# A change to a kernel

A Trainium2 kernel in Tile for eight cores. Each change is traced through the code before it is run; then its result is given, and at the end why.

## The inputs

From the reference program:

~~~python
D_MODEL = 2048
BATCH = 1
SEQ = 512
DEPTH = 1
DEC_BATCH = 1
DEC_SEQ = 256
PAST_LEN = 128
MIX_WIDTH = D_MODEL
ATTN_HEAD_DIM = 128
ATTN_WIDTH = MIX_WIDTH // 2
ATTN_HEADS = ATTN_WIDTH // ATTN_HEAD_DIM
DILATED_PATTERNS = ((128, 1), (512, 4), (2048, 16))
ATTN_BLOCK = 64
DN_KEY_DIM = 128
DN_VAL_DIM = 128
DN_VAL_WIDTH = MIX_WIDTH - ATTN_WIDTH
DN_HEADS = DN_VAL_WIDTH // DN_VAL_DIM
DN_KEY_WIDTH = DN_HEADS * DN_KEY_DIM
DN_CONV_CH = 2 * DN_KEY_WIDTH + DN_VAL_WIDTH
CONV_WIDTH = 5
CHUNK = 64
N_DIR = 2
PROJ_SIZES = (ATTN_WIDTH, ATTN_WIDTH, ATTN_WIDTH, ATTN_WIDTH,
              DN_KEY_WIDTH, DN_KEY_WIDTH, DN_VAL_WIDTH, DN_VAL_WIDTH,
              N_DIR * DN_HEADS, N_DIR * DN_HEADS)
PROJ_WIDTH = sum(PROJ_SIZES)
NORM_EPS = 1e-6
NEG_BIG = -1e30
kernel_name = 'hybrid_dilated_attn_gated_deltanet_encoder'
_drawn_inputs = setup_float32
def setup_float32(seed: int = 0) -> dict:
    key = jax.random.key(0)
    ks = jax.random.split(key, 11)
    f32 = jnp.float32
    x_prompt = jax.random.normal(ks[0], (BATCH, SEQ, D_MODEL), f32)
    x_sample = jax.random.normal(ks[1], (DEC_BATCH, DEC_SEQ, D_MODEL), f32)
    norm_in_gain = 1.0 + 0.02 * jax.random.normal(ks[2], (DEPTH, D_MODEL), f32)
    w_in = jax.random.normal(ks[3], (DEPTH, D_MODEL, PROJ_WIDTH), f32) * (D_MODEL ** -0.5)
    conv_w = jax.random.normal(ks[4], (DEPTH, CONV_WIDTH, DN_CONV_CH), f32) * (CONV_WIDTH ** -0.5)
    a_log = jnp.log(jax.random.uniform(ks[5], (DEPTH, N_DIR, DN_HEADS), f32, minval=1.0, maxval=16.0))
    dt = jnp.exp(jax.random.uniform(ks[6], (DEPTH, N_DIR, DN_HEADS), f32,
                                    minval=float(np.log(1e-3)), maxval=float(np.log(1e-1))))
    dt_bias = dt + jnp.log(-jnp.expm1(-dt))
    delta_norm_gain = 1.0 + 0.02 * jax.random.normal(ks[7], (DEPTH, DN_VAL_DIM), f32)
    w_out = jax.random.normal(ks[8], (DEPTH, MIX_WIDTH, D_MODEL), f32) * (MIX_WIDTH ** -0.5)
    final_norm_gain = 1.0 + 0.02 * jax.random.normal(ks[9], (D_MODEL,), f32)
    return {'x_prompt': x_prompt, 'x_sample': x_sample, 'norm_in_gain': norm_in_gain, 'w_in': w_in,
            'conv_w': conv_w, 'a_log': a_log, 'dt_bias': dt_bias, 'delta_norm_gain': delta_norm_gain,
            'w_out': w_out, 'final_norm_gain': final_norm_gain}
def setup_float32(seed=0):
    import zlib
    import numpy as np
    out = dict(_drawn_inputs(seed))
    spreads = {}
    factors = {'norm_in_gain': 4.217, 'delta_norm_gain': 6.963, 'final_norm_gain': 2.786}
    for name, (base, spread) in spreads.items():
        noise = np.random.default_rng([zlib.crc32(name.encode()), seed]).standard_normal(out[name].shape)
        drawn = base * np.exp(spread * noise) if base else spread * noise
        out[name] = jnp.asarray(drawn.astype(out[name].dtype))
    for name, factor in factors.items():
        out[name] = (out[name] * factor).astype(out[name].dtype)
    return out
def setup_inputs():
    return {k: jnp.asarray(v).astype(jnp.bfloat16) for k, v in setup_float32(0).items()}
~~~

## The kernel

This version passes the check below.

~~~python
import math
import numpy as np
import concourse.bass as bass
from concourse import mybir
BF = mybir.dt.bfloat16
F32 = mybir.dt.float32
ALU = mybir.AluOpType
ACT = mybir.ActivationFunctionType
D = 2048
KT = 16
NT = 6
NINST = 12
BIG = 1e30
def input_shard_spec():
    return {}
def _np_bf16(a):
    import ml_dtypes
    return np.ascontiguousarray(a).astype(ml_dtypes.bfloat16)
def _bias_strips():
    p = np.arange(128)[:, None]
    f = np.arange(896)[None, :]
    d = np.abs(f - 384 - p)
    c = (d <= 64).astype(np.float64) + ((d % 4 == 0) & (d <= 256)) + ((d % 16 == 0) & (d <= 1024))
    strips = []
    for h in range(8):
        slope = 2.0 ** (-(h + 1))
        v = np.where(c > 0, -slope * d + np.log(np.maximum(c, 1)), -BIG) * math.sqrt(128.0)
        strips.append(v)
    return np.stack(strips).astype(np.float32)
def _merge_masks():
    p = np.arange(128)[:, None]
    f = np.arange(128)[None, :]
    out = np.zeros((2, 7, 128, 128))
    for li, b in enumerate([1, 2, 4, 8, 16, 32, 64]):
        same = (p // (2 * b)) == (f // (2 * b))
        plow = (p // b) % 2
        flow = (f // b) % 2
        out[0, li] = same & (plow == 1) & (flow == 0)
        out[1, li] = same & (plow == 0) & (flow == 1)
    return out
def kernel(tc, ins, outs):
    nc = tc.nc
    pid = nc.partition_id()
    V, S, G, PE = nc.vector, nc.scalar, nc.gpsimd, nc.tensor
    p = np.arange(128)[:, None]
    f = np.arange(128)[None, :]
    strips_d = nc.inline_tensor(_bias_strips(), name="c_strips")
    f32c = np.zeros((128, 2, 128), np.float32)
    f32c[:, 0] = np.where(p <= f, 0, -BIG)
    f32c[:, 1] = np.where(p >= f, 0, -BIG)
    f32c_d = nc.inline_tensor(f32c, name="c_f32")
    mm = _merge_masks()
    bfc = np.zeros((128, 7, 128))
    bfc[:, 0] = p == f
    bfc[:, 1] = 1.0
    bfc[:, 2] = p <= f
    bfc[:, 3] = p >= f
    bfc[:, 4] = (p // 32) == (f // 32)
    bfc[:, 5] = mm[1, 5]
    bfc[:, 6] = mm[0, 5]
    bfc_d = nc.inline_tensor(_np_bf16(bfc), name="c_bf")
    ident_d = nc.inline_tensor(_np_bf16(np.eye(128)), name="c_id")
    cmp_c = np.zeros((128, 11, 32))
    cmp_c[:, 0] = (p % 32) == f[:, :32]
    for d in range(2):
        for li in range(5):
            full = mm[d, li]
            for q in range(4):
                blk = full[q * 32:(q + 1) * 32, q * 32:(q + 1) * 32]
                cmp_c[q * 32:(q + 1) * 32, 1 + d * 5 + li] = blk.T if li == 0 else -blk
    cmp_d = nc.inline_tensor(_np_bf16(cmp_c), name="c_cmp")
    x_p, x_s, w_in, conv_w = ins["x_prompt"], ins["x_sample"], ins["w_in"], ins["conv_w"]
    w_out = ins["w_out"]
    def xrows(t):
        return x_p[0, t * 128:(t + 1) * 128, :] if t < 4 else x_s[0, (t - 4) * 128:(t - 3) * 128, :]
    ctx = []
    def pool(**kw):
        cm = tc.tile_pool(**kw)
        ctx.append(cm)
        return cm.__enter__()
    C = pool(name="const", bufs=1)
    X = pool(name="xw", bufs=1)
    R3 = pool(name="rot", bufs=6)
    psA = pool(name="psA", bufs=2, space=bass.MemoryType.PSUM)
    psB = pool(name="psB", bufs=3, space=bass.MemoryType.PSUM)
    psC = pool(name="psC", bufs=3, space=bass.MemoryType.PSUM)
    def bank(dtype=F32, pl=None):
        pl = pl or psB
        n = 512 if dtype == F32 else 1024
        return pl.tile([128, n], dtype, name="bk")
    wblk = {}
    G_AQ, G_AK, G_AV, G_AG, G_DQ, G_DK, G_DV, G_DG = range(8)
    SLOT = {G_DG: 0, G_AG: 4096, G_DK: 8192, G_DQ: 12288, G_DV: 16384, G_AK: 20480, G_AQ: 24576, G_AV: 28672}
    def load_w(g, q=nc.sync):
        w = X.tile([128, KT, 128], BF, name=f"w{g}", offset=SLOT[g])
        q.dma_start(out=w[:], in_=w_in[0, :, bass.ds(pid * 128 + g * 1024, 128)].rearrange("(k p) c -> p k c", p=128))
        wblk[g] = w
    def gain_w(g, eng, parts):
        n = KT // parts
        for k0 in range(0, KT, n):
            eng.tensor_tensor(wblk[g][:, k0:k0 + n, :], wblk[g][:, k0:k0 + n, :],
                              gcols[:, k0:k0 + n].unsqueeze(2).broadcast_to([128, n, 128]), op=ALU.mult)
    xT = C.tile([128, KT, 768], BF, name="xT", tag="big")
    PAIRS = ((512, x_s, 0), (0, x_p, 0), (256, x_p, 256))
    def load_xT(pi, k0=0, nk=KT):
        lo, src, r0 = PAIRS[pi]
        nc.sync.dma_start_transpose(out=xT[:, k0:k0 + nk, lo:lo + 256], in_=src[0, r0:r0 + 256, k0 * 128:(k0 + nk) * 128])
    idt = C.tile([128, 128], BF, name="idt")
    nc.sync.dma_start(out=idt[:], in_=ident_d[:, :])
    ident = idt[:]
    rows_t = C.tile([32, 128], BF, name="rows")
    nc.sync.dma_start(out=rows_t[0:16, :], in_=ins["norm_in_gain"][0, :].rearrange("(k c) -> k c", c=128))
    load_xT(0, 0, 8)
    load_w(G_DK, nc.scalar)
    load_xT(0, 8, 8)
    load_xT(1)
    wab = C.tile([128, KT, 32], BF, name="wab")
    nc.scalar.dma_start(out=wab[:], in_=w_in[0, :, 8192:8224].rearrange("(k p) c -> p k c", p=128))
    for g in range(3):
        nc.scalar.dma_start(out=rows_t[16 + g * 5:21 + g * 5, :], in_=conv_w[0, :, bass.ds(pid * 128 + g * 1024, 128)])
    nc.scalar.dma_start(out=rows_t[31:32, :], in_=ins["delta_norm_gain"][:, :])
    load_xT(2)
    load_w(G_DV)
    bfc_t = C.tile([128, 7, 128], BF, name="bfc")
    nc.sync.dma_start(out=bfc_t[:], in_=bfc_d[:, :, :])
    al_t = C.tile([128, 2, 8], BF, name="al")
    nc.sync.dma_start(out=al_t[:], in_=ins["a_log"][0:1, :, :].broadcast_to([128, 2, 8]))
    dt_t = C.tile([128, 2, 8], BF, name="dt")
    nc.sync.dma_start(out=dt_t[:], in_=ins["dt_bias"][0:1, :, :].broadcast_to([128, 2, 8]))
    f32c_t = C.tile([128, 2, 128], F32, name="f32c")
    nc.sync.dma_start(out=f32c_t[:], in_=f32c_d[:, :, :])
    load_w(G_DQ)
    cmp_t = C.tile([128, 11, 32], BF, name="cmp")
    nc.sync.dma_start(out=cmp_t[:], in_=cmp_d[:, :, :])
    for g in (G_AK, G_AQ, G_AV):
        load_w(g)
    strip = C.tile([128, 896], F32, name="strip")
    nc.sync.dma_start(out=strip[:], in_=strips_d[bass.ds(pid, 1), :, :].rearrange("o p f -> p (o f)"))
    for g in (G_AG, G_DG):
        load_w(g)
    xres = C.tile([128, NT, 256], BF, name="xres")
    nc.sync.dma_start(out=xres[:, 0:4, :], in_=x_p[0, :, bass.ds(pid * 256, 256)].rearrange("(t p) c -> p t c", p=128))
    nc.sync.dma_start(out=xres[:, 4:6, :], in_=x_s[0, :, bass.ds(pid * 256, 256)].rearrange("(t p) c -> p t c", p=128))
    fgain = C.tile([128, 256], BF, name="fgain")
    nc.sync.dma_start(out=fgain[:], in_=ins["final_norm_gain"][bass.ds(pid * 256, 256)].unsqueeze(0).broadcast_to([128, 256]))
    wo = X.tile([128, KT, 256], BF, name="wo", offset=8192)
    nc.sync.dma_start(out=wo[:], in_=w_out[0, :, bass.ds(pid * 256, 256)].rearrange("(k p) c -> p k c", p=128))
    pw = C.tile([128, 1], F32, name="pw")
    G.memset(pw[:], -0.5)
    ones_t = C.tile([128, 1], BF, name="ones_t")
    G.memset(ones_t[:], 1.0)
    Ze = C.tile([128, NINST, 128], BF, name="Ze")
    Xe = C.tile([128, NINST, 128], BF, name="Xe")
    Ye = C.tile([128, NINST, 128], BF, name="Ye")
    G.memset(Ze[:], 0.0)
    G.memset(Xe[:], 0.0)
    G.memset(Ye[:], 0.0)
    def rsqrt_cols(out, in_, n):
        G.tensor_tensor(out, in_, pw[:].broadcast_to([128, n]), op=ALU.pow)
    def flat(ap):
        return ap.rearrange("p a b -> p (a b)")
    def hilo(col, n):
        hl = R3.tile([128, 2, n], BF, name=f"hl{n}")
        V.tensor_copy(hl[:, 0, :], col)
        V.tensor_tensor(hl[:, 1, :], col, hl[:, 0, :], op=ALU.subtract)
        return hl
    def row_bcast(ps, col, n):
        hl = hilo(col, n)
        for i in range(n):
            for h in range(2):
                PE.matmul(ps[:, i * 128:(i + 1) * 128], lhsT=hl[:, h, i:i + 1].broadcast_to([128, 128]), rhs=ident,
                          start=(h == 0), stop=(h == 1))
    last_act = {}
    def act_after(inst, *keys):
        for k in keys:
            for prev in last_act.get(k, []):
                tc.add_manual_dep(inst.ins, prev.ins.name,
                                  mybir.DependencyInfo(mybir.DependencyClass.NoSync, mybir.DependencyReason.DATA),
                                  reason="table order")
        return inst
    def act_mark(key, inst):
        last_act.setdefault(key, []).append(inst)
        return inst
    rstd = C.tile([128, NT], F32, name="rstd")
    rowb = C.tile([128, 768], F32, name="rowb")
    cols = C.tile([128, 32], F32, name="cols")
    gcols = cols[:, 0:16]
    wb = psA.tile([128, 512], F32, name="bk")
    for i in range(22):
        PE.matmul(wb[:], lhsT=Ze[:, 0, :], rhs=Ze[:, 0:4, :].rearrange("p a b -> p (a b)"), start=True, stop=True)
    bkc = bank(BF)
    PE.transpose(bkc[:, 0:16], rows_t[0:16, :], ident[0:16, 0:16])
    V.tensor_copy(cols[:, 0:16], bkc[:, 0:16])
    gain_w(G_DK, V, 2)
    sqx = {}
    def ssq_square(pi):
        lo = PAIRS[pi][0]
        for kh in range(2):
            sq = R3.tile([128, 8, 256], BF, name="sqx", tag="r4")
            xs = xT[:, kh * 8:(kh + 1) * 8, lo:lo + 256]
            if kh:
                V.tensor_tensor(sq[:], xs, xs, op=ALU.mult)
            else:
                S.activation(sq[:], xs, ACT.Square)
            sqx[(pi, kh)] = sq
    def ssq_mm(pi):
        t0 = PAIRS[pi][0] // 128
        bs = bank(F32, psC)
        for ti in range(2):
            for k in range(KT):
                PE.matmul(bs[:, ti:ti + 1], lhsT=sqx[(pi, k // 8)][:, k % 8, ti * 128:(ti + 1) * 128], rhs=ones_t[:],
                          start=(k == 0), stop=(k == KT - 1))
        ms = R3.tile([128, 2], F32, name="ms")
        V.tensor_scalar(ms[:], bs[:, 0:2], 1.0 / D, 1e-6, op0=ALU.mult, op1=ALU.add)
        rsqrt_cols(rstd[:, t0:t0 + 2], ms[:], 2)
    def rowb_mm(pi):
        lo = PAIRS[pi][0]
        br = bank(F32, psC)
        row_bcast(br, rstd[:, lo // 128:lo // 128 + 2], 2)
        S.copy(rowb[:, lo:lo + 256], br[:, 0:256])
    WIDE = ((512, 256), (0, 512))
    def project(g, evac, order=WIDE):
        for lo, n in order:
            b = bank(F32, psA)
            for k in range(KT):
                PE.matmul(b[:, 0:n], lhsT=wblk[g][:, k, :], rhs=xT[:, k, lo:lo + n], start=(k == 0), stop=(k == KT - 1))
            evac(b[:, 0:n], lo, n)
    PADW = 512 + 4 + 256 + 4
    conv2 = {}
    cin = {}
    def conv_proj(gi, g, order=WIDE, defer=False):
        buf = C.tile([128, PADW], BF, name=f"cin{gi}")
        cin[gi] = buf
        G.memset(buf[:, 0:2], 0.0)
        G.memset(buf[:, 514:518], 0.0)
        G.memset(buf[:, 774:776], 0.0)
        def ev(ps, lo, n):
            off = 518 if lo == 512 else 2 + lo
            V.tensor_tensor(buf[:, off:off + n], ps, rowb[:, lo:lo + n], op=ALU.mult)
        for o in order:
            held = []
            project(g, lambda ps, lo, n: held.append((ps, lo, n)), (o,))
            if defer:
                yield
            ev(*held[0])
            yield
    def conv_act(gi, lo, n, *after, pl=None):
        if gi not in conv2:
            conv2[gi] = C.tile([128, 768], BF, name=f"cv{gi}")
        o, buf = conv2[gi], cin[gi]
        off = 0 if lo == 0 else 516
        b = bank(F32, pl)
        for tap in range(5):
            PE.matmul(b[:, 0:n], lhsT=diag[:, gi * 5 + tap, :], rhs=buf[:, off + tap:off + tap + n],
                      start=(tap == 0), stop=(tap == 4))
        th = R3.tile([128, 512], F32, name="th", tag="r4")
        act_mark(f"tanh{gi}", act_after(S.activation(th[:, 0:n], b[:, 0:n], ACT.Tanh, scale=0.5), *after))
        V.scalar_tensor_tensor(o[:, lo:lo + n], th[:, 0:n], 1.0, b[:, 0:n], op0=ALU.add, op1=ALU.mult)
    wsel = C.tile([128, KT, 4], BF, name="wsel")
    ab = C.tile([128, NT, 4], F32, name="ab")
    babs = bank(F32, psB)
    def ab_pair(t0):
        for t in (t0, t0 + 1):
            for k in range(KT):
                PE.matmul(babs[:, t * 4:(t + 1) * 4], lhsT=xT[:, k, t * 128:(t + 1) * 128], rhs=wsel[:, k, :],
                          start=(k == 0), stop=(k == KT - 1))
    kproj = conv_proj(1, G_DK, ((512, 256), (0, 256), (256, 256)), True)
    V.tensor_copy(wsel[:], wab[:, :, bass.ds(pid, 25)][:, :, 0:25:8])
    V.tensor_tensor(wsel[:], wsel[:], gcols.unsqueeze(2).broadcast_to([128, KT, 4]), op=ALU.mult)
    for pi in range(3):
        ssq_square(pi)
    def warm(n):
        for _ in range(n):
            PE.matmul(wb[:], lhsT=Ze[:, 0, :], rhs=Ze[:, 0:4, :].rearrange("p a b -> p (a b)"), start=True, stop=True)
    man = tc.manual_schedule(engines={mybir.EngineType.PE})
    man.__enter__()
    next(kproj)
    ssq_mm(0)
    warm(4)
    rowb_mm(0)
    next(kproj)
    next(kproj)
    ssq_mm(1)
    bkc2 = bank(BF)
    PE.transpose(bkc2[:, 0:32], rows_t[:, :], ident[0:32, 0:32])
    V.tensor_copy(cols[:, 16:32], bkc2[:, 16:32])
    ab_pair(4)
    ab_pair(0)
    rowb_mm(1)
    next(kproj)
    next(kproj)
    ssq_mm(2)
    ab_pair(2)
    dngain = C.tile([128, 1], F32, name="dngain")
    V.tensor_scalar(dngain[:], cols[:, 31:32], 0.5, None, op0=ALU.mult)
    diag = C.tile([128, 15, 128], BF, name="diag", tag="d4")
    for j in (5, 6, 7, 8, 9):
        V.tensor_scalar(diag[:, j, :], ident, cols[:, 16 + j:17 + j], None, op0=ALU.mult)
    rowb_mm(2)
    next(kproj)
    for j in (10, 11, 12, 13, 14, 0, 1, 2, 3, 4):
        V.tensor_scalar(diag[:, j, :], ident, cols[:, 16 + j:17 + j], None, op0=ALU.mult)
    for g in (G_DV, G_DQ, G_AK, G_AQ, G_AV, G_AG, G_DG):
        gain_w(g, G, 4)
    aqT = C.tile([128, 768], BF, name="aqT")
    akT = C.tile([128, 768], BF, name="akT")
    vtok = C.tile([128, NT, 128], BF, name="vtok")
    sdg = C.tile([128, 768], BF, name="sdg")
    sag = C.tile([128, 768], BF, name="sag")
    mixA = C.tile([128, 768], BF, name="mixA")
    mixD = C.tile([128, 768], BF, name="mixD")
    finished = set()
    def row_ev(dst):
        return lambda ps, lo, n: V.tensor_tensor(dst[:, lo:lo + n], ps, rowb[:, lo:lo + n], op=ALU.mult)
    def cin_ev(gi):
        buf = C.tile([128, PADW], BF, name=f"cin{gi}")
        cin[gi] = buf
        G.memset(buf[:, 0:2], 0.0)
        G.memset(buf[:, 514:518], 0.0)
        G.memset(buf[:, 774:776], 0.0)
        def ev(ps, lo, n):
            off = 518 if lo == 512 else 2 + lo
            V.tensor_tensor(buf[:, off:off + n], ps, rowb[:, lo:lo + n], op=ALU.mult)
        return ev
    def gate_ev(dst):
        def ev(ps, lo, n):
            gp = R3.tile([128, 512], F32, name="gp", tag="r4")
            V.tensor_tensor(gp[:, 0:n], ps, rowb[:, lo:lo + n], op=ALU.mult)
            th = R3.tile([128, 512], F32, name="th", tag="r4")
            act_after(S.activation(th[:, 0:n], gp[:, 0:n], ACT.Tanh, scale=0.5), "ln")
            V.scalar_tensor_tensor(dst[:, lo:lo + n], th[:, 0:n], 1.0, gp[:, 0:n], op0=ALU.add, op1=ALU.mult)
        return ev
    def background():
        for g, ev in ((G_DV, cin_ev(2)), (G_DQ, cin_ev(0)), (G_AK, row_ev(akT)), (G_AQ, row_ev(aqT)), (G_AV, None),
                      (G_AG, gate_ev(sag)), (G_DG, gate_ev(sdg))):
            if ev is None:
                for t0, n in ((4, 2), (0, 4)):
                    b = bank(F32, psA)
                    for i in range(n):
                        for k in range(KT):
                            PE.matmul(b[:, i * 128:(i + 1) * 128], lhsT=xT[:, k, (t0 + i) * 128:(t0 + i + 1) * 128],
                                      rhs=wblk[g][:, k, :], start=(k == 0), stop=(k == KT - 1))
                            yield 0.066
                    for i in range(n):
                        S.activation(vtok[:, t0 + i, :], b[:, i * 128:(i + 1) * 128], ACT.Copy, scale=rstd[:, t0 + i:t0 + i + 1])
            else:
                for lo, n in WIDE:
                    b = bank(F32, psA)
                    for k in range(KT):
                        PE.matmul(b[:, 0:n], lhsT=wblk[g][:, k, :], rhs=xT[:, k, lo:lo + n], start=(k == 0), stop=(k == KT - 1))
                        if k < KT - 1:
                            yield n / 1950.0
                    ev(b[:, 0:n], lo, n)
                    yield n / 1950.0
            finished.add(g)
    bg = background()
    side_box = [None, None, 0.0]
    side_done = set()
    def side_step():
        side_box[2] = 0.0
        side_box[1] = next(side_box[0], "end")
    def side_ready():
        return side_box[0] is not None and side_box[1] != "end" and (side_box[1] is None or side_box[1] in finished)
    def fill(us):
        while us > 0:
            if side_ready() and side_box[2] >= 1.2:
                side_step()
                us -= 0.3
                continue
            c = next(bg, None)
            if c is None:
                if not side_ready():
                    return
                side_step()
                us -= 0.6
                continue
            us -= c
            side_box[2] += c
    def need(tag):
        while tag not in side_done:
            if side_ready():
                side_step()
                if tag not in side_done:
                    fill(0.5)
            else:
                if next(bg, None) is None:
                    raise RuntimeError(tag)
    knT = C.tile([128, 768], BF, name="knT")
    for lo, n in WIDE:
        conv_act(1, lo, n)
    fill(0.5)
    kbr = {}
    V.tensor_tensor(ab[:], babs[:, 0:NT * 4].rearrange("p (t c) -> p t c", c=4),
                    rstd[:].unsqueeze(2).broadcast_to([128, NT, 4]), op=ALU.mult)
    abv = ab[:].rearrange("p t c -> p c t")
    z = C.tile([128, 4, NT], F32, name="z")
    alc = C.tile([128, 2], F32, name="alc")
    V.tensor_copy(alc[:], al_t[:, :, bass.ds(pid, 1)].rearrange("p a b -> p (a b)"))
    dtc = C.tile([128, 2], F32, name="dtc")
    V.tensor_copy(dtc[:], dt_t[:, :, bass.ds(pid, 1)].rearrange("p a b -> p (a b)"))
    V.tensor_scalar(z[:, 0:2, :], abv[:, 0:2, :], -1.0, None, op0=ALU.mult)
    V.tensor_tensor(z[:, 2:4, :], abv[:, 2:4, :], dtc[:].unsqueeze(2).broadcast_to([128, 2, NT]), op=ALU.add)
    nz = C.tile([128, 4, NT], F32, name="nz")
    V.tensor_scalar(nz[:], z[:], -1.0, None, op0=ALU.mult)
    V.tensor_tensor(nz[:], nz[:], z[:], op=ALU.min)
    act_mark("preln", S.activation(nz[:], nz[:], ACT.Exp))
    act_mark("preln", S.activation(alc[:], alc[:], ACT.Exp))
    i_ln = S.activation(nz[:], nz[:], ACT.Ln, bias=1.0)
    act_mark("ln", act_after(i_ln, "preln", "tanh1"))
    V.scalar_tensor_tensor(z[:], z[:], 0.0, nz[:], op0=ALU.max, op1=ALU.add)
    V.tensor_scalar(alc[:], alc[:], -1.0, None, op0=ALU.mult)
    gg = C.tile([128, 2, NT], F32, name="gg")
    V.tensor_tensor(gg[:], z[:, 2:4, :], alc[:].unsqueeze(2).broadcast_to([128, 2, NT]), op=ALU.mult)
    ghl = C.tile([128, 2, 2, NT], BF, name="ghl")
    V.tensor_copy(ghl[:, 0], gg[:])
    V.tensor_tensor(ghl[:, 1], gg[:], ghl[:, 0], op=ALU.subtract)
    def knorm_ssq(lo, n):
        nt = n // 128
        sqk = R3.tile([128, 512], BF, name="sqk", tag="r2")
        S.activation(sqk[:, 0:n], conv2[1][:, lo:lo + n], ACT.Square)
        bq = bank()
        for i in range(nt):
            PE.matmul(bq[:, i:i + 1], lhsT=sqk[:, i * 128:(i + 1) * 128], rhs=ones_t[:], start=True, stop=True)
        kn = R3.tile([128, 4], F32, name="kn")
        V.tensor_scalar(kn[:, 0:nt], bq[:, 0:nt], 4e-6, None, op0=ALU.add)
        kr = R3.tile([128, 4], F32, name="kr")
        rsqrt_cols(kr[:, 0:nt], kn[:, 0:nt], nt)
        kbr[lo] = kr
    def knorm_apply(lo, n):
        br = bank()
        row_bcast(br, kbr[lo][:, 0:n // 128], n // 128)
        V.tensor_tensor(knT[:, lo:lo + n], conv2[1][:, lo:lo + n], br[:, 0:n], op=ALU.mult)
    gccol = C.tile([128, 2, NT], F32, name="gccol")
    gcb = C.tile([128, 2, NT], F32, name="gcb")
    gcrow = C.tile([128, 2, NT, 128], F32, name="gcrow")
    ET = C.tile([128, 2, NT, 128], BF, name="ET", tag="et3")
    def decay(d):
        lm = bfc_t[:, 2 + d, :]
        b = bank()
        for h in range(2):
            PE.matmul(b[:, 0:NT], lhsT=lm, rhs=ghl[:, h, d, :], start=(h == 0), stop=(h == 1))
        V.tensor_copy(gccol[:, d, :], b[:, 0:NT])
        V.tensor_tensor(gcb[:, d, :], gccol[:, d, :], z[:, d, :], op=ALU.add)
        for t0, n in ((4, 2), (0, 4)):
            b = bank()
            for i in range(n):
                for h in range(2):
                    PE.matmul(b[:, i * 128:(i + 1) * 128], lhsT=ghl[:, h, d, t0 + i:t0 + i + 1].broadcast_to([128, 128]),
                              rhs=lm, start=(h == 0), stop=(h == 1))
            S.copy(gcrow[:, d, t0:t0 + n, :].rearrange("p a b -> p (a b)"), b[:, 0:n * 128])
        ex = R3.tile([128, NT, 128], F32, name="ex", tag="r4")
        for t in (4, 5, 0, 1, 2, 3):
            V.scalar_tensor_tensor(ex[:, t, :], gcrow[:, d, t, :], gcb[:, d, t:t + 1], f32c_t[:, d, :],
                                   op0=ALU.subtract, op1=ALU.add)
        act_after(S.activation(ET[:, d], ex[:], ACT.Exp), "ln")
    knorm_ssq(512, 256)
    fill(0.5)
    knorm_ssq(0, 512)
    fill(0.5)
    decay(0)
    knorm_apply(512, 256)
    knorm_apply(0, 512)
    decay(1)
    fill(0.8)
    M = C.tile([128, 2, NT, 128], BF, name="M", tag="a3")
    for t0, n in ((4, 2), (0, 4)):
        bkk = bank()
        for i in range(n):
            sl = slice((t0 + i) * 128, (t0 + i + 1) * 128)
            PE.matmul(bkk[:, i * 128:(i + 1) * 128], lhsT=knT[:, sl], rhs=knT[:, sl], start=True, stop=True)
        for d in range(2):
            V.tensor_tensor(M[:, d, t0:t0 + n, :], ET[:, d, t0:t0 + n, :],
                            bkk[:, 0:n * 128].rearrange("p (a b) -> p a b", b=128), op=ALU.mult)
    Mv = M[:].rearrange("p d t f -> p (d t) f")
    Mb = C.tile([128, NINST, 128], BF, name="Mb", tag="mbu")
    M32 = C.tile([128, NINST, 128], BF, name="M32", tag="m32")
    egc = C.tile([128, 2, NT], F32, name="egc")
    kdec = C.tile([128, 2, NT], F32, name="kdec")
    egl = C.tile([128, 2, NT], F32, name="egl")
    ktok = C.tile([128, NT, 128], BF, name="ktok")
    dvtok = C.tile([128, NT, 128], BF, name="dvtok")
    def to_tok(src, dst, scale, pl=None):
        b = bank(BF, pl)
        for t in range(NT):
            PE.transpose(b[:, t * 128:(t + 1) * 128], src[:, t * 128:(t + 1) * 128], ident)
        S.activation(dst[:].rearrange("p a b -> p (a b)"), b[:, 0:768], ACT.Copy, scale=scale)
    runs = ((0, 5, 1), (1, 4, 1), (0, 1, 3), (1, 0, 3))
    def inst(d, t):
        return d * 6 + t
    kg = C.tile([128, NINST, 128], BF, name="kg")
    Kd = C.tile([128, NINST, 128], BF, name="Kd")
    def kd_kg():
        act_after(S.activation(egc[:], gccol[:], ACT.Exp), "ln")
        gl = C.tile([128, 2, NT], F32, name="gl")
        V.tensor_copy(gl[:, 0, :], gcrow[:, 0, :, 127])
        V.tensor_copy(gl[:, 1, :], gcrow[:, 1, :, 0])
        V.tensor_tensor(kdec[:], gl[:], gcb[:], op=ALU.subtract)
        act_after(S.activation(kdec[:], kdec[:], ACT.Exp), "ln")
        act_after(S.activation(egl[:], gl[:], ACT.Exp), "ln")
        for d, t0, n in runs:
            for t in range(t0, t0 + n):
                S.activation(kg[:, inst(d, t), :], ktok[:, t, :], ACT.Copy, scale=egc[:, d, t:t + 1])
        for d, ts in ((0, (4, 0, 1, 2)), (1, (5, 1, 2, 3))):
            for t in ts:
                V.tensor_scalar(Kd[:, inst(d, t), :], ktok[:, t, :], kdec[:, d, t:t + 1], None, op0=ALU.mult)
    cqk = {}
    sqq = C.tile([128, 768], BF, name="sqq")
    qrow = C.tile([128, 2, NT, 128], BF, name="qrow", tag="q3")
    qe = C.tile([128, 2, 768], BF, name="qe")
    inT = C.tile([128, 2, NT, 128], BF, name="inT")
    def side():
        yield G_DV
        for lo, n in WIDE:
            conv_act(2, lo, n, "ln", pl=psC)
            yield None
        to_tok(conv2[2], dvtok, 0.5, psC)
        side_done.add("v")
        yield G_DQ
        for lo, n in WIDE:
            conv_act(0, lo, n, "ln", pl=psC)
            yield None
        q2 = conv2[0]
        act_after(S.activation(qrow[:], gcrow[:], ACT.Exp), "ln")
        for t0, n in ((4, 2), (0, 4)):
            bqk = bank(F32, psC)
            for i in range(n):
                sl = slice((t0 + i) * 128, (t0 + i + 1) * 128)
                PE.matmul(bqk[:, i * 128:(i + 1) * 128], lhsT=knT[:, sl], rhs=q2[:, sl], start=True, stop=True)
            for d in range(2):
                V.tensor_tensor(inT[:, d, t0:t0 + n, :], ET[:, d, t0:t0 + n, :],
                                bqk[:, 0:n * 128].rearrange("p (a b) -> p a b", b=128), op=ALU.mult)
            yield None
        S.activation(sqq[:], q2[:], ACT.Square, scale=0.128)
        for d in range(2):
            V.tensor_tensor(qe[:, d, :], q2[:], qrow[:, d].rearrange("p a b -> p (a b)"), op=ALU.mult)
        side_done.add("q")
        yield G_AQ
        for sq_ in SEQS:
            for _ in softmax(*sq_):
                yield None
        side_done.add("sm")
        yield G_AG
        for sq_ in SEQS:
            attn_out(*sq_)
            yield None
        side_done.add("attn")
    SEQS = (((4, 5), 512, 256), ((0, 1, 2, 3), 0, 512))
    PTs = {}
    def softmax(tiles, base, slen):
        nk = slen // 128
        PT = C.tile([128, nk, slen], BF, name=f"PT{base}", tag=("d4" if base == 0 else "PT1"))
        PTs[base] = PT
        held = {}
        def front(qi):
            t = tiles[qi]
            b = bank(F32, psC)
            PE.matmul(b[:, 0:slen], lhsT=aqT[:, t * 128:(t + 1) * 128], rhs=akT[:, base:base + slen], start=True, stop=True)
            s = R3.tile([128, 512], F32, name="s", tag="r4")
            mx = R3.tile([128, 1], F32, name="mx")
            off = 384 - 128 * qi
            V.tensor_tensor_reduce(out=s[:, 0:slen], in0=b[:, 0:slen], in1=strip[:, off:off + slen], op0=ALU.add, op1=ALU.max,
                                   scale=128.0 ** -0.5, scalar=-3e38, accum_out=mx[:])
            V.tensor_scalar(mx[:], mx[:], -1.0, None, op0=ALU.mult)
            pr = R3.tile([128, 512], BF, name="pr", tag="r2")
            l = R3.tile([128, 1], F32, name="l")
            act_after(S.activation(pr[:, 0:slen], s[:, 0:slen], ACT.Exp, bias=mx[:], accum_out=l[:]), "ln")
            V.reciprocal(l[:], l[:])
            V.tensor_scalar(pr[:, 0:slen], pr[:, 0:slen], l[:], 0.5, op0=ALU.mult, op1=ALU.mult)
            held[qi] = pr
        def back(qi):
            b = bank(BF, psC)
            for kt in range(nk):
                PE.transpose(b[:, kt * 128:(kt + 1) * 128], held[qi][:, kt * 128:(kt + 1) * 128], ident)
            S.copy(PT[:, :, qi * 128:(qi + 1) * 128], b[:, 0:slen].rearrange("p (a b) -> p a b", b=128))
        for qi in range(len(tiles) + 1):
            if qi < len(tiles):
                front(qi)
                yield
            if qi:
                back(qi - 1)
                yield
    def attn_out(tiles, base, slen):
        nk = slen // 128
        b = bank()
        for kt in range(nk):
            PE.matmul(b[:, 0:slen], lhsT=vtok[:, tiles[kt], :], rhs=PTs[base][:, kt, :], start=(kt == 0), stop=(kt == nk - 1))
        V.tensor_tensor(mixA[:, base:base + slen], b[:, 0:slen], sag[:, base:base + slen], op=ALU.mult)
    def q32(q):
        return slice(q * 32, (q + 1) * 32)
    def vtrans(dst, src):
        V.transpose(flat(dst[:]), flat(src[:]))
    def expand(dst, src, plan):
        for q, ds_, on_act in plan:
            (S.copy if on_act else V.tensor_copy)(dst[q32(q), ds_, q32(q)], src[q32(q), ds_, :])
    ALLI = slice(0, NINST)
    FULLPLAN = ((0, ALLI, False), (1, ALLI, True), (2, ALLI, False), (3, ALLI, False))
    mc = C.tile([128, NINST, 32], BF, name="mc")
    for q in range(4):
        ps = q32(q)
        V.tensor_tensor(mc[ps].rearrange("p (d t) f -> p d t f", d=2), M[ps, :, :, q32(q)],
                        cmp_t[ps, 1:11:5, :].unsqueeze(2).broadcast_to([32, 2, 6, 32]), op=ALU.mult)
    Zc = C.tile([128, NINST, 32], BF, name="Zc0")
    Xc = C.tile([128, NINST, 32], BF, name="Xc0")
    V.tensor_tensor(Zc[:], cmp_t[:, 0:1, :].broadcast_to([128, NINST, 32]), mc[:], op=ALU.subtract)
    for d in range(2):
        (G if d else V).tensor_tensor(Mb[:, d * 6:(d + 1) * 6, :], Mv[:, d * 6:(d + 1) * 6, :],
                                      bfc_t[:, 4:5, :].broadcast_to([128, 6, 128]), op=ALU.mult)
    vtrans(Xc, Zc)
    expand(Ze, Zc, FULLPLAN)
    for d in range(2):
        G.tensor_tensor(M32[:, d * 6:(d + 1) * 6, :], Mv[:, d * 6:(d + 1) * 6, :],
                        bfc_t[:, 5 + d:6 + d, :].broadcast_to([128, 6, 128]), op=ALU.mult)
    side_box[0] = side()
    side_step()
    fill(4.5)
    for li in range(1, 5):
        if li == 1:
            to_tok(knT, ktok, 1.0)
        if li == 2:
            kd_kg()
        b = bank()
        for i in range(NINST):
            PE.matmul(b[:, i * 32:(i + 1) * 32], lhsT=Mb[:, i, :], rhs=Xc[:, i, :], start=True, stop=True)
        fill(0.7)
        Yc = R3.tile([128, NINST, 32], BF, name="Yc", tag="r2")
        V.tensor_tensor(Yc[:].rearrange("p (d t) f -> p d t f", d=2), b[:, 0:384].rearrange("p (d t f) -> p d t f", d=2, f=32),
                        cmp_t[:, 1 + li:7 + li:5, :].unsqueeze(2).broadcast_to([128, 2, 6, 32]), op=ALU.mult)
        b2 = bank()
        PE.matmul(b2[:, 0:384], lhsT=ident, rhs=flat(Xc[:]), start=True, stop=False)
        for i in range(NINST):
            PE.matmul(b2[:, i * 32:(i + 1) * 32], lhsT=Ze[:, i, :], rhs=Yc[:, i, :], start=False, stop=(i == NINST - 1))
        Xn = C.tile([128, NINST, 32], BF, name=f"Xc{li}")
        S.copy(flat(Xn[:]), b2[:, 0:384])
        Xc = Xn
        Zc = C.tile([128, NINST, 32], BF, name=f"Zc{li}")
        vtrans(Zc, Xc)
        expand(Ze, Zc, FULLPLAN)
        fill(1.8)
    DI = (slice(0, 6), slice(6, 12))
    expand(Xe, Xc, ((0, DI[0], True), (1, DI[0], False), (2, DI[1], True), (3, DI[1], False)))
    HI32 = (((1, 0), (3, 2)), ((0, 1), (2, 3)))
    b = bank()
    for i in range(NINST):
        PE.matmul(b[:, i * 32:(i + 1) * 32], lhsT=M32[:, i, :], rhs=Xc[:, i, :], start=True, stop=True)
    bv = b[:, 0:384].rearrange("p (i f) -> p i f", f=32)
    Yc = R3.tile([128, NINST, 32], BF, name="Yc", tag="r2")
    V.tensor_copy(flat(Yc[:]), b[:, 0:384])
    for d in range(2):
        for j, (hi, lo) in enumerate(HI32[d]):
            (V.tensor_copy if j else S.copy)(Ye[q32(hi), DI[d], q32(lo)], bv[q32(hi), DI[d], :])
    fill(0.8)
    b2 = bank()
    b3 = bank()
    for i in range(NINST):
        PE.matmul(b2[:, i * 32:(i + 1) * 32], lhsT=Ze[:, i, :], rhs=Yc[:, i, :], start=True, stop=True)
    for i in range(NINST):
        PE.matmul(b3[:, i * 32:(i + 1) * 32], lhsT=Ye[:, i, :], rhs=Zc[:, i, :], start=True, stop=True)
    b2v = b2[:, 0:384].rearrange("p (i f) -> p i f", f=32)
    b3v = b3[:, 0:384].rearrange("p (i f) -> p i f", f=32)
    for d in range(2):
        hi, lo = HI32[d][d]
        V.tensor_scalar(Xe[q32(hi), DI[d], q32(lo)], b2v[q32(hi), DI[d], :], -1.0, None, op0=ALU.mult)
    for d in range(2):
        for j, (hi, lo) in enumerate(HI32[d]):
            dst, src = Ze[q32(lo), DI[d], q32(hi)], b3v[q32(lo), DI[d], :]
            if j:
                V.tensor_scalar(dst, src, -1.0, None, op0=ALU.mult)
            else:
                S.activation(dst, src, ACT.Copy, scale=-1.0)
    fill(1.0)
    H64 = (slice(0, 64), slice(64, 128))
    for d in range(2):
        lo, hi = H64[d], H64[1 - d]
        b = bank()
        for i in range(6):
            PE.matmul(b[:, i * 64:(i + 1) * 64], lhsT=Mv[lo, d * 6 + i, :], rhs=Xe[lo, d * 6 + i, lo], start=True, stop=True)
        (V.tensor_copy if d else S.copy)(Ye[hi, DI[d], lo], b[hi, 0:384].rearrange("p (i f) -> p i f", f=64))
    fill(0.7)
    for d in range(2):
        lo, hi = H64[d], H64[1 - d]
        b2 = bank()
        for i in range(6):
            PE.matmul(b2[:, i * 64:(i + 1) * 64], lhsT=Ye[hi, d * 6 + i, :], rhs=Ze[hi, d * 6 + i, hi], start=True, stop=True)
        src = b2[lo, 0:384].rearrange("p (i f) -> p i f", f=64)
        if d:
            V.tensor_scalar(Ze[lo, DI[d], hi], src, -1.0, None, op0=ALU.mult)
        else:
            S.activation(Ze[lo, DI[d], hi], src, ACT.Copy, scale=-1.0)
    Zf = Ze
    groups = ((4, 2), (10, 2), (0, 4), (6, 4))
    need("v")
    U = C.tile([128, NINST, 128], BF, name="U", tag="mbu")
    W = C.tile([128, NINST, 128], BF, name="W", tag="m32")
    for i0, n in groups:
        d, t0 = i0 // 6, i0 % 6
        b = bank()
        for i in range(n):
            PE.matmul(b[:, i * 128:(i + 1) * 128], lhsT=Zf[:, i0 + i, :], rhs=dvtok[:, t0 + i, :], start=True, stop=True)
        (S.copy if d else V.tensor_copy)(flat(U[:, i0:i0 + n, :]), b[:, 0:n * 128])
    for d, t0, n in runs:
        b = bank()
        for i in range(n):
            PE.matmul(b[:, i * 128:(i + 1) * 128], lhsT=Zf[:, inst(d, t0) + i, :], rhs=kg[:, inst(d, t0) + i, :], start=True, stop=True)
        (V.tensor_copy if d else S.copy)(flat(W[:, inst(d, t0):inst(d, t0) + n, :]), b[:, 0:n * 128])
    fill(1.0)
    MT = C.tile([128, NINST, 128], BF, name="MT", tag="x64")
    for d, ts in ((0, (1, 2)), (1, (2, 1))):
        for t in ts:
            i = inst(d, t)
            b = bank()
            PE.matmul(b[:, 0:128], lhsT=W[:, i, :], rhs=Kd[:, i, :], start=True, stop=True)
            V.scalar_tensor_tensor(MT[:, i, :], ident, egl[:, d, t:t + 1], b[:, 0:128], op0=ALU.mult, op1=ALU.subtract)
    fill(0.8)
    St = {}
    chains = [(0, (4, 5)), (1, (5, 4)), (0, (0, 1, 2, 3)), (1, (3, 2, 1, 0))]
    for n in range(3):
        for d, seq in chains:
            if n >= len(seq) - 1:
                continue
            t = seq[n]
            i = inst(d, t)
            prev = St.get((d, t))
            b = bank()
            PE.matmul(b[:, 0:128], lhsT=Kd[:, i, :], rhs=U[:, i, :], start=True, stop=(prev is None))
            if prev is not None:
                PE.matmul(b[:, 0:128], lhsT=MT[:, i, :], rhs=prev[:], start=False, stop=True)
            st = C.tile([128, 128], BF, name=f"St{d}_{seq[n + 1]}")
            (V.tensor_copy if d else S.copy)(st[:], b[:, 0:128])
            St[(d, seq[n + 1])] = st
        fill(0.7)
    need("q")
    QeT = C.tile([128, NINST, 128], BF, name="QeT", tag="et3")
    for d, t0, n in runs:
        b = bank()
        for i in range(n):
            PE.matmul(b[:, i * 128:(i + 1) * 128], lhsT=W[:, inst(d, t0) + i, :], rhs=inT[:, d, t0 + i, :], start=True, stop=True)
        V.tensor_tensor(flat(QeT[:, inst(d, t0):inst(d, t0) + n, :]), qe[:, d, t0 * 128:(t0 + n) * 128], b[:, 0:n * 128], op=ALU.subtract)
    oT = C.tile([128, 768], F32, name="oT", tag="oT")
    orow = C.tile([128, 768], F32, name="orow", tag="orow")
    def dn_out(tiles, base, slen):
        nt = len(tiles)
        b = bank()
        for n, t in enumerate(tiles):
            o = b[:, n * 128:(n + 1) * 128]
            ops = []
            for d in range(2):
                i = inst(d, t)
                ops.append((U[:, i, :], inT[:, d, t, :]))
                if (d, t) in St:
                    ops.append((St[(d, t)][:], QeT[:, i, :]))
            for m, (l_, r_) in enumerate(ops):
                PE.matmul(o, lhsT=l_, rhs=r_, start=(m == 0), stop=(m == len(ops) - 1))
        sq = R3.tile([128, 512], BF, name="osq", tag="r2")
        S.activation(sq[:, 0:slen], b[:, 0:slen], ACT.Square)
        V.tensor_scalar(oT[:, base:base + slen], b[:, 0:slen], dngain[:], None, op0=ALU.mult)
        yield
        b2 = bank()
        for n, t in enumerate(tiles):
            PE.matmul(b2[:, n:n + 1], lhsT=sq[:, n * 128:(n + 1) * 128], rhs=ones_t[:], start=True, stop=False)
            PE.matmul(b2[:, n:n + 1], lhsT=sqq[:, t * 128:(t + 1) * 128], rhs=ones_t[:], start=False, stop=True)
        om = R3.tile([128, 4], F32, name="om")
        V.tensor_scalar(om[:, 0:nt], b2[:, 0:nt], 1.0 / 128, 128 * 4e-12, op0=ALU.mult, op1=ALU.add)
        orr = R3.tile([128, 4], F32, name="orr")
        rsqrt_cols(orr[:, 0:nt], om[:, 0:nt], nt)
        yield
        br = bank()
        row_bcast(br, orr[:, 0:nt], nt)
        V.tensor_tensor(orow[:, base:base + slen], oT[:, base:base + slen], br[:, 0:slen], op=ALU.mult)
        yield
    for g_ in (dn_out(*SEQS[0]), dn_out(*SEQS[1])):
        for _ in g_:
            fill(1.2)
    need("attn")
    while G_DG not in finished:
        fill(0.5)
    for _, base, slen in SEQS:
        V.tensor_tensor(mixD[:, base:base + slen], orow[:, base:base + slen], sdg[:, base:base + slen], op=ALU.mult)
    allA = X.tile([128, 8, 768], BF, name="allA", offset=16384)
    allDp = X.tile([128, 8, 512], BF, name="allDp", offset=28672)
    allDs = X.tile([128, 8, 256], BF, name="allDs", offset=36864)
    grp = [list(range(8))]
    with tc.collective(replica_groups=grp, shared_outs=[allA[:], allDp[:], allDs[:]], sems=3) as cc:
        for j, (dst, src) in enumerate(((allA, mixA[:]), (allDs, mixD[:, 512:768]), (allDp, mixD[:, 0:512]))):
            inc = cc.remote_dma_broadcast_einops(dst[:], src, remote_sem=cc.sems[j], repeat="R p f -> S p R f")
            cc.wait_inc(cc.sems[j], inc, acquire=[dst[:]])
    pieces = ((4, 5), (0, 1), (2,), (3,))
    ylen = [len(tl) * 258 for tl in pieces]
    ybig = C.tile([128, 8 * sum(ylen)], BF, name="ybig", tag="big")
    yall = [ybig[:, 8 * sum(ylen[:i]):8 * sum(ylen[:i + 1])].rearrange("p (r f) -> p r f", r=8) for i in range(len(pieces))]
    ysend = [C.tile([128, n], BF, name=f"ysend{i}") for i, n in enumerate(ylen)]
    yssq = C.tile([128, NT], F32, name="yssq")
    acc = {t: bank(F32, pl) for t, pl in zip((4, 5, 0, 1, 2, 3), (psA, psA, psB, psB, psB, psC))}
    for tiles in pieces:
        for t in tiles:
            for k in range(8):
                PE.matmul(acc[t][:, 0:256], lhsT=allA[:, k, t * 128:(t + 1) * 128], rhs=wo[:, k, :], start=(k == 0), stop=False)
    with tc.collective(replica_groups=grp, shared_outs=yall, sems=len(pieces)) as cc:
        for pi, tiles in enumerate(pieces):
            m = len(tiles)
            for ti, t in enumerate(tiles):
                b = acc[t][:, 0:256]
                for k in range(8):
                    l_ = allDs[:, k, (t - 4) * 128:(t - 3) * 128] if t >= 4 else allDp[:, k, t * 128:(t + 1) * 128]
                    PE.matmul(b, lhsT=l_, rhs=wo[:, 8 + k, :], start=False, stop=(k == 7))
                y = R3.tile([128, 256], F32, name="y", tag="r2")
                V.tensor_tensor(y[:], b, xres[:, t, :], op=ALU.add)
                jk = R3.tile([128, 256], BF, name="jk", tag="r2")
                S.activation(jk[:], y[:], ACT.Square, accum_out=yssq[:, t:t + 1])
                V.tensor_tensor(ysend[pi][:, ti * 256:(ti + 1) * 256], y[:], fgain[:], op=ALU.mult)
                hi = ysend[pi][:, m * 256 + ti:m * 256 + ti + 1]
                V.tensor_copy(hi, yssq[:, t:t + 1])
                V.tensor_tensor(ysend[pi][:, m * 257 + ti:m * 257 + ti + 1], yssq[:, t:t + 1], hi, op=ALU.subtract)
            inc = cc.remote_dma_broadcast_einops(yall[pi], ysend[pi][:], remote_sem=cc.sems[pi], repeat="R p f -> S p R f")
            cc.wait_inc(cc.sems[pi], inc, acquire=[yall[pi]])
    man.__exit__(None, None, None)
    for pi, tiles in enumerate(pieces):
        ya = yall[pi]
        m = len(tiles)
        tot = R3.tile([128, 2], F32, name="tot")
        V.tensor_reduce(tot[:, 0:m], ya[:, :, m * 256:m * 258].rearrange("p r (h t) -> p t h r", t=m), axis=mybir.AxisListType.XY, op=ALU.add)
        V.tensor_scalar(tot[:, 0:m], tot[:, 0:m], 1.0 / D, 1e-6, op0=ALU.mult, op1=ALU.add)
        rf = R3.tile([128, 2], F32, name="rf")
        rsqrt_cols(rf[:, 0:m], tot[:, 0:m], m)
        for ti, t in enumerate(tiles):
            yo = R3.tile([128, 8, 256], BF, name="yo", tag="r4")
            V.tensor_scalar(yo[:], ya[:, :, ti * 256:(ti + 1) * 256], rf[:, ti:ti + 1], None, op0=ALU.mult)
            dst = outs[0][0, t * 128:(t + 1) * 128, :] if t < 4 else outs[1][0, (t - 4) * 128:(t - 3) * 128, :]
            nc.sync.dma_start(out=dst, in_=yo[:].rearrange("p a b -> p (a b)"))
    for cm in reversed(ctx):
        cm.__exit__(None, None, None)
~~~

## The check

Each version is built for the chip and then run in the instruction-level simulator with its race detector on. The run must end, and the outputs must be finite and agree with the reference within bounds. A version can fail by a data race, a semaphore race, a deadlock, NaN or inf, wrong values, a read of memory that it has not written, or a refusal by the build. The simulator fills memory that was never written with NaN and refuses most reads of bytes that still belong to an earlier tile. Tile gives a tile its slot at its first write; tiles of one tag take their slots in the order in which the code first writes them, while other ready work may be reordered; a deadlock over slots is found when the kernel is built.

## Change 1, to the kernel above

~~~diff
--- before.py
+++ after.py
@@ -2,6 +2,12 @@
 import numpy as np
 import concourse.bass as bass
 from concourse import mybir
+from concourse.libnrt import (
+    TRN2_NUM_CORES_PER_NODE,
+    PhysicalAddress,
+    get_dma_mask_from_physical,
+    logical_to_physical_core_id,
+)
 BF = mybir.dt.bfloat16
 F32 = mybir.dt.float32
 ALU = mybir.AluOpType
@@ -11,6 +17,11 @@
 NT = 6
 NINST = 12
 BIG = 1e30
+def _node_alike():
+    n = TRN2_NUM_CORES_PER_NODE
+    return all(logical_to_physical_core_id(c, 0, trn_type="TRN2") == logical_to_physical_core_id(c, 1, trn_type="TRN2")
+               for c in range(n))
+SWN = TRN2_NUM_CORES_PER_NODE * (1 if _node_alike() else 4)
 def input_shard_spec():
     return {}
 def _np_bf16(a):
@@ -810,8 +821,20 @@
                 hi = ysend[pi][:, m * 256 + ti:m * 256 + ti + 1]
                 V.tensor_copy(hi, yssq[:, t:t + 1])
                 V.tensor_tensor(ysend[pi][:, m * 257 + ti:m * 257 + ti + 1], yssq[:, t:t + 1], hi, op=ALU.subtract)
-            inc = cc.remote_dma_broadcast_einops(yall[pi], ysend[pi][:], remote_sem=cc.sems[pi], repeat="R p f -> S p R f")
-            cc.wait_inc(cc.sems[pi], inc, acquire=[yall[pi]])
+            for arm in tc.SwitchCoreId([mybir.EngineType.Pool], n=SWN):
+                rank = arm.logical % 8
+                dst_phys = logical_to_physical_core_id(arm.logical - rank, arm.node_id_4, trn_type="TRN2")
+                to = PhysicalAddress.from_phys(dst_phys)
+                cc.remote_dma_fused([bass.RemoteDMATransfer(
+                    dma_engine_mask=get_dma_mask_from_physical(arm.pa.phys, dst_phys),
+                    srcs=[ysend[pi][:]],
+                    dsts=[bass.Dst(yall[pi][:, rank, :], rid=to.rid, pnc=to.pnc, write_sem=cc.sems[pi].sem)],
+                    alu_op=bass.HOSTGEN_ALU_COPY)])
+                if rank == 0:
+                    n_eng = sum(bin(get_dma_mask_from_physical(
+                        logical_to_physical_core_id(arm.logical + r, arm.node_id_4, trn_type="TRN2"), dst_phys)).count("1")
+                        for r in range(8))
+                    cc.wait_inc(cc.sems[pi], n_eng, acquire=[yall[pi]])
     man.__exit__(None, None, None)
     for pi, tiles in enumerate(pieces):
         ya = yall[pi]
~~~

### Trace

1. The diff, hunk by hunk.
 - Hunk 1 adds imports: `TRN2_NUM_CORES_PER_NODE`, `PhysicalAddress`, `get_dma_mask_from_physical`, `logical_to_physical_core_id`.
 - Hunk 2 adds `_node_alike` and `SWN`, the number of arms of a per-core switch.
 - Hunk 3 replaces the broadcast of `ysend[pi]` and its wait. Each arm now issues one `remote_dma_fused` into `yall[pi][:, rank, :]` of one destination core, and increments `cc.sems[pi]` there. The `wait_inc` moves under `if rank == 0:`. It touches `ybig` (tag "big"), four `ysend` tiles and four semaphores. No PSUM bank or PE instruction changes.

2. Do the new names have definitions before use? The four imports feed hunk 2 and hunk 3. `SWN` is set at module level from `TRN2_NUM_CORES_PER_NODE`, before `kernel` runs. `bass.RemoteDMATransfer`, `bass.Dst` and `bass.HOSTGEN_ALU_COPY` are attributes of a module already imported. Their definitions are not printed, so their acceptance by the builder stays open and is not counted as a fault.

3. Which core receives? The destination is `logical_to_physical_core_id(arm.logical - rank, ...)` with `rank = arm.logical % 8`.
 - Logical core 0: rank 0, destination logical 0.
 - Logical core 3: rank 3, destination logical 0.
 - Logical core 7: rank 7, destination logical 0.
 - In a second group, logical core 11: rank 3, destination logical 8.
 Every sender of a group of eight therefore writes to the group's rank 0. No printed transfer of `ysend` targets ranks 1 to 7. The removed line had `repeat="R p f -> S p R f"` in a broadcast over the same replica group, so each core formerly got all eight slices.

4. Do source and destination shapes match? For piece 0, `m = 2`, so `ysend[0]` is [128, 516]. `yall[0]` is viewed as [128, 8, 516], and its slice at `rank` is [128, 516]. For piece 2 the width is 258 on both sides, and for piece 3 it is again 258. Ranks 0 to 7 fill the eight slices of rank 0's copy exactly once, without overlap.

5. Does rank 0 wait for enough increments? `n_eng` adds the set bits of the engine mask from each of the eight sources to `dst_phys`, r = 0 to 7. Each sender uses the mask from its own `arm.pa.phys` to that destination. In the rank 0 arm `arm.logical + r` names exactly these senders. If each engine named in a mask posts one increment, the sum equals the arrivals; the Trainium skill (page on DMA) says that each participating engine's last descriptor is a strongly ordered +1 that lands after that engine's data. How the remote form accounts for this is not printed, but the two expressions agree. Each piece has its own semaphore, `cc.sems[0]` to `cc.sems[3]`, so pieces do not mix their counts.

6. Can the conditional wait make a cycle? Rank 0 waits on `cc.sems[pi]` after having issued its own transfer. Ranks 1 to 7 issue and go on without a wait, so their sends for pieces 0 to 3 do not depend on rank 0's wait in the printed lines. No printed cycle follows. The collective's ready handshake is not printed.

7. What waits left with the removed line? On every core it had `cc.wait_inc(cc.sems[pi], inc, acquire=[yall[pi]])`. Rank 0 has a replacement. On ranks 1 to 7 nothing waits for data, and by step 3 none arrives. Is that harmless, because those cores stop using `yall`?

8. The consumers are unchanged and unconditional. After `man.__exit__`, every core runs `ya = yall[pi]`, then `V.tensor_reduce(tot[:, 0:m], ya[:, :, m * 256:m * 258]...)`, then `V.tensor_scalar(yo[:], ya[:, :, ti * 256:(ti + 1) * 256], ...)`, and stores `yo` to `outs`. No line guards these by rank, so cores 1 to 7 read all of `ybig`.

9. Who writes `ybig` on cores 1 to 7? Its only mentions are the `C.tile` line, the `yall` views, `shared_outs=yall`, the transfer destination and the reads. `shared_outs` names the buffers but carries no data in the printed text. There is no memset. So those bytes have no write under the new tile on seven cores.

10. What lies there instead? `xT` has the tag "big" too, and `C` has `bufs=1`. `xT` is 16 * 768 = 12288 bf16 elements, 24576 B per partition. `ybig` is 8 * (516 + 516 + 258 + 258) = 12384 elements, 24768 B. The shared slot therefore holds old `xT` data in its first 24576 B, and the last 192 B were never covered by `xT`.

11. The first trip, piece 0 on core 1: the reduce reads columns 512 to 515 of each of eight rows of 516, offsets 512 to 4127. All of these are bytes last written as `xT`. A middle trip, piece 1, starts at 4128 and reads old `xT` bytes likewise.

12. The last trip, piece 3, starts at element 10320. Rank slice 7 spans 12126 to 12383, and its two sum columns are 12382 and 12383. Both lie beyond 12288, so the reduce takes never-written bytes, which the simulator fills with NaN. If stale reads were let through, this piece would give NaN in `tot` and `rf`, and earlier pieces would give normalised old inputs.

13. Could a data race on `ysend` or rank 0's `ybig` come earlier? Each `ysend{i}` is its own tile, written once per piece, and no later line rewrites it. Remote writes hit disjoint rank slices. Before them, the last readers of `xT` are the projections; `while G_DG not in finished` precedes `mixD`, and the first collective lies between. The printed lines show no earlier conflict.

14. The forecast weighs one certain fault. Cores 1 to 7 read `ybig` without any write, starting with piece 0, where the bytes still belong to `xT`. This holds on every schedule. NaN from step 12 and wrong values come behind it. The change could survive only if cores other than rank 0 were neither policed nor compared, which no printed line establishes. The expected first failure is the read of data of an earlier tile.

Verdict before the run: it reads memory that it has not written, or goes out of bounds (chance of passing: 20 in 100).

### Result

The version read memory that it had not written, or went out of bounds.

~~~text
concourse.bass_interp.WorkerFailure: Worker process crashed during simulation: 2 (exit code 1), 3 (exit code 1), 4 (exit code 1), 5 (exit code 1), 6 (exit code 1)
Worker 2 raised RuntimeError: Attempt to read data for sbuf tensor ybig_1740 (id: 181) accessed memory that's potentially conflicting with
- xT_119 (line 114, id: 6)
(The other workers' errors are in this exception's `raised`, and on stderr.)
~~~

## Why change 1 failed

Another version passed the same check. Against the failing version (the hunks that bear on the fault; 7 others are left out):

~~~diff
--- before.py
+++ after.py
@@ -91,6 +91,7 @@
         return cm.__enter__()
     C = pool(name="const", bufs=1)
     X = pool(name="xw", bufs=1)
+    YX = pool(name="yx", bufs=1)
     R3 = pool(name="rot", bufs=6)
     psA = pool(name="psA", bufs=2, space=bass.MemoryType.PSUM)
     psB = pool(name="psB", bufs=3, space=bass.MemoryType.PSUM)
@@ -796,8 +797,10 @@
             cc.wait_inc(cc.sems[j], inc, acquire=[dst[:]])
     pieces = ((4, 5), (0, 1), (2,), (3,))
     ylen = [len(tl) * 258 for tl in pieces]
-    ybig = C.tile([128, 8 * sum(ylen)], BF, name="ybig", tag="big")
+    ybig = YX.tile([128, 8 * sum(ylen)], BF, name="ybig", offset=0)
     yall = [ybig[:, 8 * sum(ylen[:i]):8 * sum(ylen[:i + 1])].rearrange("p (r f) -> p r f", r=8) for i in range(len(pieces))]
+    for ya in yall:
+        G.memset(ya, 0.0)
     ysend = [C.tile([128, n], BF, name=f"ysend{i}") for i, n in enumerate(ylen)]
     yssq = C.tile([128, NT], F32, name="yssq")
     acc = {t: bank(F32, pl) for t, pl in zip((4, 5, 0, 1, 2, 3), (psA, psA, psB, psB, psB, psC))}
~~~

Change 1 turned an all-to-all broadcast into a gather. The destination is `logical_to_physical_core_id(arm.logical - rank, ...)`, so all eight transfers of `ysend[pi]` land on the group's rank 0. The readers stayed unconditional: `ya = yall[pi]` and the `V.tensor_reduce` over `ya` run on every core. On ranks 1 to 7 nothing writes `ybig`. It shares tag "big" with `xT` in a pool with `bufs=1`, so the read meets bytes of `xT`, as the message says. The reading instruction is likely piece 0's reduce; the message does not name it. The workers listed are 2 to 6; worker 1, the one receiver among the eight, is not listed.

The rule is the check's own: most reads of bytes still belonging to an earlier tile are refused.

The repair's `for ya in yall:` with `G.memset(ya, 0.0)` gives every byte a write under `ybig`, and the tile moves to pool `YX`. In the hunks shown, ranks 1 to 7 still receive nothing and store outputs computed from zeros, so for them this only silences the check. If the 7 hunks left out do not change that, the pass means that those outputs are not compared.

On a chip (not run) no such refusal is known; by the code, ranks 1 to 7 would store values made from leftover bytes, while rank 0's data is unaffected.

The trace in hindsight. The forecast was right. Steps 3, 8 and 9 decided it: all sends go to rank 0, the reads are unguarded, and `ybig` has no other writer. The sizes recount: 12288 elements or 24576 B for `xT`, 12384 or 24768 B for `ybig`, offsets 512 to 4127, and 12126 to 12383.

Step 6 is false in "Rank 0 waits on `cc.sems[pi]`": `cc.wait_inc` by default executes nothing. It declares a count that later accesses of `yall[pi]` wait for, and the join pads the arms announcing less.

Steps 2, 5 and 6 left doubts to unprinted lines; the run shows that the build accepted the new calls, though not the count in `n_eng`. Step 14's doubt whether other cores were policed is settled: they were. Step 9's list of mentions omits `acquire=[yall[pi]]`, which writes nothing, so its conclusion stands. Step 12's "normalised old inputs" does not hold: `tot` would sum 16 raw `xT` values per row, which can be negative, and a negative number has no real power of -0.5.

To carry over. When a broadcast becomes a gather to one rank, check that every read of the destination buffer on the other ranks is either removed or preceded by a local write under that tile.
